# A change to a kernel

A Trainium2 kernel in raw Bass. Each change is traced through the code before it is run; then its result is given, and at the end why.

## The inputs

From the reference program:

~~~python
D_MODEL = 1024
BATCH = 1
SEQ = 512
DEPTH = 1
ATTN_HEADS = 8
ATTN_HEAD_DIM = 64
ATTN_V_DIM = 2 * ATTN_HEAD_DIM
ATTN_QBLOCK = 128
LAMBDA_BASE = 0.8
LAMBDA_SCALE = 0.6
LAMBDA_DECAY = 0.3
NUM_BUCKETS = 32
MAX_DISTANCE = 128
SSM_EXPAND = 2
D_INNER = SSM_EXPAND * D_MODEL
SSM_HEAD_DIM = 64
SSM_HEADS = D_INNER // SSM_HEAD_DIM
SSM_GROUPS = 8
SSM_HEADS_PER_GROUP = SSM_HEADS // SSM_GROUPS
D_STATE = 128
CONV_WIDTH = 4
SSM_CHUNK = 128
CONV_DIM = D_INNER + 2 * SSM_GROUPS * D_STATE
N_BRANCHES = 2
N_EXPERTS = 32
TOP_K = 4
D_EXPERT = D_MODEL
SWIGLU_LIMIT = 7.0
SWIGLU_ALPHA = 1.702
MOE_BLOCK = 128
RMS_EPS = 1e-6
SSM_EPS = 1e-5
Q_COLS = ATTN_HEADS * 2 * ATTN_HEAD_DIM
K_COLS = ATTN_HEADS * 2 * ATTN_HEAD_DIM
V_COLS = ATTN_HEADS * ATTN_V_DIM
Z_COLS = D_INNER
XBC_COLS = CONV_DIM
DT_COLS = SSM_HEADS
GATE_COLS = N_BRANCHES * D_MODEL
IN_COLS = Q_COLS + K_COLS + V_COLS + Z_COLS + XBC_COLS + DT_COLS + GATE_COLS
~~~

The reference program's inputs, by name, type and shape:

~~~text
x: float32 [1, 512, 1024]
g_mix: float32 [1, 1024]
w_in: float32 [1, 1024, 11296]
q_norm_g: float32 [1, 64]
k_norm_g: float32 [1, 64]
lambda_q1: float32 [1, 64]
lambda_k1: float32 [1, 64]
lambda_q2: float32 [1, 64]
lambda_k2: float32 [1, 64]
attn_sub_g: float32 [1, 128]
rel_bias: float32 [32, 8]
w_attn_o: float32 [1, 1024, 1024]
conv_w: float32 [1, 4, 4096]
conv_b: float32 [1, 4096]
dt_bias: float32 [1, 32]
a_log: float32 [1, 32]
d_skip: float32 [1, 32]
ssm_norm_g: float32 [1, 2048]
w_ssm_o: float32 [1, 2048, 1024]
w_out: float32 [1, 1024, 1024]
g_ffn: float32 [1, 1024]
w_router: float32 [1, 1024, 32]
b_router: float32 [1, 32]
w1: float32 [1, 32, 1024, 2048]
b1: float32 [1, 32, 2048]
w2: float32 [1, 32, 1024, 1024]
b2: float32 [1, 32, 1024]
~~~

## The kernel

This version passes the check below. Parts that the changes do not touch are left out, as marked.

~~~python
import math
from contextlib import ExitStack
import numpy as np
import concourse.bass as bass
from concourse import mybir
F32 = mybir.dt.float32
F32R = mybir.dt.float32r
I32 = mybir.dt.int32
U32 = mybir.dt.uint32
ALU = mybir.AluOpType
ACT = mybir.ActivationFunctionType
AX = mybir.AxisListType.X
P = 128
D = 1024
T = 512
KT = D // P
NT = T // P
# ... lines 18 to 25 left out
MRAW, MSPLIT = 3, 3
TILE_PIECES = 5
GRAW, GSPLIT = 2, 2
# ... lines 29 to 43 left out
E = 32
TOPK = 4
CAP, CS = 128, 64
# ... lines 47 to 50 left out
NB = E + NOV + 1
# ... lines 52 to 55 left out
PLACE = {"S": [("S", n) if m == 1 else ("B", n) for m, n in STEP],
         "B": [("B", 4 + n) if m == 1 else ("S", KT + n) for m, n in STEP]}
RAW, RAW_OV, SPLIT = 8, 6, 3
# ... lines 59 to 72 left out
W = 2 * D
# ... lines 74 to 100 left out
    def __init__(self, sem, per_step=1, unit=1, base=0):
        self.sem, self.per_step, self.unit = sem, per_step, unit
        self.first = base + (1 if unit == 1 else 0)
    def at(self, step, k):
        assert k > 0 or self.first or not isinstance(step, int) or step > 0
        return step * (self.per_step * self.unit) + (k * self.unit + self.first)
# ... lines 107 to 109 left out
class Again:
    def __init__(self, sem, base):
        self.sem, self.base = sem, base
    def at(self, n):
        return self.base + n
class Chain:
    def __init__(self, sem, per_step=0):
        self.sem, self.per_step, self.base, self.n = sem, per_step, 0, 0
# ... lines 118 to 120 left out
    def link(self, ins):
        self.n += 1
        ins.then_inc(self.sem, 1)
        at = self.base + self.n
        self.eng.wait_ge(self.sem, at if self.step is None else self.step * self.per_step + at)
    def end(self, steps=1):
        if self.step is not None:
            assert self.n == self.per_step, ("links per step", self.n, self.per_step)
        self.base += self.n * steps
        self.n = 0
class Arena:
    def __init__(self, tensor, size):
        self.t, self.size, self.at = tensor, size, 0
    def reset(self, at=0):
        self.at = at
# ... lines 136 to 152 left out
def decoder_layer(nc, x, small, consts, onehot_rows, gffn, rel_bias, par, w_mix, w_dt, w_tail, w_rt, w1, w2, b12,
                  tok_ids, pads, out):
    with ExitStack() as ctx:
        def sb(name, shape, dt=F32):
            return ctx.enter_context(nc.sbuf_tensor(name, shape, dt))
# ... lines 158 to 161 left out
        h2_rows = nc.dram_tensor("h2_rows", (T, D), F32, kind="Internal").ap()
# ... lines 163 to 170 left out
        bank = [ctx.enter_context(nc.psum_tensor(f"bank{b}", [P, 512], F32)) for b in range(8)]
# ... lines 172 to 176 left out
        keep = sb("keep", [P, 23552])
# ... lines 178 to 185 left out
        def cn(name, a=0, n=None):
            o, w = CONST[name]
            return cst[:, o + a:o + (w if n is None else a + n)]
        ident, tri, after, ones, block_ones = cn("ident"), cn("tri"), cn("after"), cn("ones"), cn("block")
# ... lines 190 to 254 left out
        dt_ready, dt_read, a_ready, cums_ready, decays_ready = (
            sem("dt_ready"), sem("dt_read"), sem("a_ready"), sem("cums_ready"), sem("decays_ready"))
        acum_ready, acum_out = Again(dt_read, 2), rows_in[0]
        dist_ready, dist_read, dist_out, lam_ready = sem("dist_ready"), sem("dist_read"), sem("dist_out"), sem("lam_ready")
# ... lines 259 to 281 left out
        dve_step, act_step = Chain(sem("dve_step")), Chain(sem("act_step"))
# ... lines 283 to 289 left out
        gffn_in, wrt_in, b12_in = Again(ident_in, 16), Again(wdt_in, 16), Again(small_in, 16)
        res_ready, wout_used, x1_ready = sem("res_ready"), sem("wout_used"), sem("x1_ready")
        x1T_ready, x1T_read, rstd_ready = Again(hT_banks, 2 * NT), Again(hT_read, 2 * NT), Again(rms_ready, NT)
        gw_ready, x1g_ready, h2_ready = Again(hlo_ready, NT), Again(hhi_ready, 2 * NT), Again(h_ready, NT)
        h2_out = [sem(f"h2_out{t}") for t in range(2)]
        logit_ready, mask_ready, pos_ready = sem("logit_ready"), sem("mask_ready"), sem("pos_ready")
        hot_ready, hot_used, table_ready, slots_ready = (sem("hot_ready"), sem("hot_used"), Again(dtp_ready, 1),
                                                         Again(dtp_read, 1))
        iota_ready, route_consts = Chain(sem("iota_ready")), sem("route_consts")
        total_ready, count_ready, order_ready, rank_ready, blocks_ready = (
# ... lines 300 to 306 left out
        hi_ready, lo_ready, b_used, s_used = sem("hi_ready"), sem("lo_ready"), sem("b_used"), sem("s_used")
        gather_b, gather_s = sig("gather_b", 1, 16), sig("gather_s", 1, 16)
        tx_ready, xh_ready, xl_ready = sig("tx_ready", 2), sig("xh_ready", 2), sig("xl_ready", 2)
        ta_ready, ah_ready, al_ready = sig("ta_ready", 2), sig("ah_ready", 2), sig("al_ready", 2)
        sl_ready, u_ready, act_ready, yrow_ready = (sig("sl_ready", 2), sig("u_ready", 2), sig("act_ready", 2),
                                                    sig("yrow_ready", 2))
        txs_ready, xsm_ready, tas_ready, as_ready = sig("txs_ready"), sig("xsm_ready"), sig("tas_ready"), sig("as_ready")
# ... lines 314 to 319 stand in the diff
        fin_in = [Again(x_in[t], 32) for t in range(NT)]
        cols_ready, hot_last = sem("cols_ready"), sem("hot_last")
# ... lines 322 to 325 left out
        mixT = keep[:, 0:12288].rearrange("p (a n) -> p a n", a=3 * KT)
# ... lines 327 to 330 left out
        wout_in = (Again(piece_in[0].sem, (HEADS * PIECES // MRAW + 2) * 16),
                   Again(piece_in[1].sem, (HEADS * PIECES // MRAW + 1) * 16),
                   Again(piece_in[2].sem, (HEADS * PIECES // MRAW + 1) * 16))
# ... lines 334 to 343 left out
        first = [big[:, 6 * W + n * W:7 * W + n * W] for n in range(SPLIT)]
        x1_buf = keep[:, 0:4096].rearrange("p (a n) -> p a n", a=NT)
        h2_buf = keep[:, 5632:7680].rearrange("p (a n) -> p a n", a=2)
# ... lines 347 to 349 left out
        gffn_sb, wrt_sb, onehot = lasting.take(D), lasting.take(KT, E), lasting.take(NT * TOPK, E)
        mv, mif, place, wgt, wsum, cnt, rank = (lasting.take(NT, 8), lasting.take(NT, TOPK), lasting.take(NT * TOPK),
# ... lines 352 to 354 left out
        NID = CAP + NT * TOPK + 1
        slot_no, entry1, row1 = yn[:, 0:CAP], yn[:, CAP:NID - 1], yn[:, NID - 1:NID]
        key_row0, key_col0, e_col = yn[:, NID:NID + E], yn[0:E, NID + E:NID + E + 1], yn[0:E, NID + E + 1:NID + E + 2]
        rt = Arena(keep, 9856)
        rt.reset(8704)
        slot_hot, lg = rt.take(2, TOPK * CAP), rt.take(NT, E)
        rt = Arena(keep, 11776)
        rt.reset(10240)
        id_hot, picked = rt.take(2, TOPK * E), rt.take(TOPK, E)
        iota_i, mask, before, total = rt.take(NID).bitcast(I32), rt.take(NT, E), rt.take(NT, E), rt.take(E)
        key_row, key_col, less, more_, place_hot = (rt.take(E), rt.take(1)[0:E], rt.take(E)[0:E], rt.take(E)[0:E],
# ... lines 366 to 379 left out
        mi = sb("mi", [P, NT, 8], U32)
        share = sb("share", [P, NT * TOPK])
        slots, rows = sb("slots", [CAP, NB], I32), sb("rows", [CAP, NB], I32)
        row_half, y_half_row, small_row = (sb(name, [P, E], I32) for name in ("row_half", "y_half_row", "small_row"))
        blk_exp = sb("blk_exp", [P, NB + 1], I32)
        ex = Arena(keep, 12288)
        ex.reset(5632)
# ... lines 387 to 392 stand in the diff
        w_lo = parts("w_lo", [P, SPLIT, W], big_base, 6 * W)
        x_hi, x_lo = parts("x_hi", [P, KT, P], keep_base, 12288), parts("x_lo", [P, KT, P], keep_base, 12288 + D)
        a_hi, a_lo = parts("a_hi", [P, KT, P], keep_base, 12288 + 2 * D), parts("a_lo", [P, KT, P], keep_base, 12288 + 3 * D)
        bias_hl = parts("bias_hl", [P, D + 512], keep_base, 4096)
        pick_b, pick_s = parts("pick_b", [P, P], keep_base, 17920), parts("pick_s", [P, P], keep_base, 17920 + P)
        small_mem = Arena(keep, 20480)
# ... lines 399 to 413 left out
        bias_ready = sem("bias_ready")
        x_rows = x.rearrange("a s d -> (a s) d")
        with nc.Block() as block:
# ... lines 417 to 495 left out
            def _(pool):
                prime(pool, seg_ready, xs_ready, gidx_ready, sidx_ready, pickb_ready, picks_ready, *spare_used[0:2])
                pool.wait_ge(decays_ready, 3)
                with pool.Fori(0, HEADS) as i:
# ... lines 500 to 502 left out
                    def make_seg(u):
                        pool.wait_ge(rows_in[u % 2].sem, rows_in[u % 2].at(i, u // 2 + 1))
                        of = seg_of[u % 2].rearrange("p k (h c) -> p k h c", h=2)
# ... lines 506 to 755 left out
            def _(dve):
# ... lines 757 to 777 left out
                def low(t):
                    r = (slice(None), slice(None), slice(t * P, (t + 1) * P))
                    dve.wait_ge(hhi_ready, 2 * (t + 1))
                    dve.tensor_tensor(h_lo[r], hT[r], h_hi[r].bitcast(F32), ALU.subtract).then_inc(hlo_ready, 1)
# ... lines 782 to 989 left out
            def _(pe):
# ... lines 991 to 1038 left out
                def project(j, n, k0=0, k1=KT):
# ... lines 1040 to 1042 left out
                    hi, lo = wm_hi[n % MSPLIT], wm_lo[n % MSPLIT]
# ... lines 1044 to 1067 left out
                def body(i, more):
                    def project_vz(t):
                        free_proj(i, 6 + t)
                        pe.wait_ge(plo_ready.sem, plo_ready.at(i, PIECES))
                        hi, lo = (w[:].rearrange("p (a b) -> p a b", a=KT) for w in (vz_hi, vz_lo))
# ... lines 1073 to 1229 left out
            def _(sp):
# ... lines 1231 to 1248 left out
                for t in range(NT):
                    if t:
                        sp.wait_ge(glo_ready.sem, glo_ready.at(0, N + 7 - t))
                    sp.dma_start(x1_buf[:, t], x_rows[t * P:(t + 1) * P, :]).then_inc(x_in[t], 16)
# ... lines 1253 to 1257 left out
                sp.dma_start(gffn_sb, gffn).then_inc(gffn_in.sem, 16)
                for n in range(SPLIT):
                    sp.dma_start(first[n], w1[0, n]).then_inc(first_in[n].sem, 16)
                sp.wait_ge(y_filled, 16 * HEADS)
                sp.wait_ge(glo_ready.sem, glo_ready.at(0, N + KT))
                for n in range(2):
                    r = slice(2 * E * n, 2 * E * n + E)
                    sp.dma_start(b12_raw[r, :].rearrange("e (a n) -> e a n", a=3), b12.rearrange(
                        "e (a h n) -> e a h n", a=3, h=2)[:, :, n, :]).then_inc(b12_in.sem, 16)
                sp.wait_ge(bias_ready, 2)
                sp.dma_start(raw[6], w1[0, 6]).then_inc(raw_in[6], 16)
                for n in (3, 4, 5):
                    sp.wait_ge(wout_used, n - 2)
# ... lines 1271 to 1276 stand in the diff
                def load(s, m, n, e):
                    if m == 1:
# ... lines 1279 to 1285 left out
                def freed(j, kind, p):
                    q = place_of(j, kind, p) - RAW
                    if q < 0 and isinstance(j, int) and j == 0:
                        if KT + q >= SPLIT:
                            sp.wait_ge(lo_ready, KT + q + 1)
# ... lines 1291 to 1300 left out
                    of, i = PLACE[before[0]][before[1]]
                    if before[0] == "B" and isinstance(n, int) and n == NPAIR:
                        of, i = "S", KT + before[1]
                    if of == "B":
                        sp.wait_ge(lo_ready, b_unit(n, i) + 1)
# ... lines 1306 to 1366 left out
            def _(pe):
                def piece(i, m, to, x, start, stop):
                    pe.wait_ge(glo_ready.sem, glo_ready.at(i, piece_count(i, m)))
                    hi, lo = g_hi[m % GSPLIT], g_lo[m % GSPLIT]
# ... lines 1371 to 1397 left out
                def residual(t, between):
# ... lines 1399 to 1415 left out
                    for k in range(KT):
# ... lines 1417 to 1424 left out
                        if k == KT - 1:
# ... lines 1426 to 1433 stand in the diff
                        for k in range(4):
                            c = (4 * half + k) * P
                            ins = pe.transpose(bank[4 + half][:, k * P:(k + 1) * P], x1_buf[:, t, c:c + P], ident)
                        ins.then_inc(x1T_ready.sem, 1)
# ... lines 1438 to 1445 left out
                def positions(t):
                    pe.wait_ge(mask_ready, t + 1)
                    to = bank[6][:, (NT + t) * E:(NT + t + 1) * E]
                    if t:
                        pe.matmul(to, ones, mask[:, 0] if t == 1 else before[:, t], start=True, stop=False)
                    pe.matmul(to, tri, mask[:, t], start=(t == 0), stop=True).then_inc(pos_ready, 1)
# ... lines 1452 to 1460 stand in the diff
                        turn(t)
                    elif k == 3:
# ... lines 1463 to 1483 stand in the diff
                    for half in range(2):
                        if not isinstance(b, int) or b > 0:
                            pe.wait_ge(al_ready.sem, al_ready.at(b - 1, half + 1))
                        for k in range(4):
                            c = (4 * half + k) * P
                            ins = pe.transpose(bank[6 + half][:, k * CAP:(k + 1) * CAP], xg[:, c:c + P],
                                               ident[0:CAP, 0:CAP])
                        ins.then_inc(tx_ready.sem, 1)
# ... lines 1492 to 1495 left out
                def turn_act_b(b, small):
                    for half in range(2):
# ... lines 1498 to 1500 left out
                        for k in range(4):
                            ins = pe.transpose(bank[6 + half][:, k * CAP:(k + 1) * CAP],
                                               act_rows[:, down_rows(4 * half + k)], ident[0:CAP, 0:CAP])
                        ins.then_inc(ta_ready.sem, 1)
                def turn_act_s(b, more):
                    pe.wait_ge(acts_ready.sem, acts_ready.at(b, 1))
                    if more:
                        pe.wait_ge(xl_ready.sem, xl_ready.at(b + 1, 2))
# ... lines 1509 to 1522 stand in the diff
                    for c in range(2):
                        pe.matmul(bank[2 * c][:], pick_s[:], bias_hl[:, c * 512:(c + 1) * 512], start=True, stop=False)
                def bias2_b(b):
                    pe.wait_ge(al_ready.sem, al_ready.at(b, 2))
                    for c in range(2):
                        r = slice(2 * E * c, 2 * E * (c + 1))
                        ins = pe.matmul(bank[4 + c][:], pick_b[r], bias_hl[r, D:D + 512], start=True, stop=False)
# ... lines 1530 to 1534 left out
                def gate_up_b(u, s, n, first=False):
                    pe.wait_ge(lo_ready, u + 1)
                    if first and n % 4 == 0:
                        pe.wait_ge(xh_ready.sem, xh_ready.at(0, n // 4 + 1))
                    hi, lo = x_hi[:, n], x_lo[:, n]
                    for x_part, w_part in ((hi, w_hi), (hi, w_lo), (lo, w_hi)):
                        if first and n % 4 == 0 and x_part is lo:
                            pe.wait_ge(xl_ready.sem, xl_ready.at(0, n // 4 + 1))
# ... lines 1543 to 1546 left out
                def down_b(u, s, n):
                    pe.wait_ge(lo_ready, u + 1)
                    for k in (2 * n, 2 * n + 1):
                        hi, lo = a_hi[:, k], a_lo[:, k]
# ... lines 1551 to 1570 left out
                def unit(j, kind, p):
                    m, n = STEP[p]
                    of, i = PLACE[kind][p]
# ... lines 1574 to 1606 left out
                        unit(j, "B", p)
                    turn_act_b(j + 1, True)
# ... lines 1609 to 1617 stand in the diff
                turn_x_s(0)
                turn_act_b(0, True)
# ... lines 1620 to 1670 left out
                def head_ov():
                    pe.wait_ge(part_ready, NADD)
                    for t in range(NT):
                        pe.wait_ge(ovhot_ready, t + 1)
                        for k in range(TOPK):
                            ins = pe.matmul(bank[7][0:CAP, 0:NOV + 1], ov_hot[:, k], ovid_hot[:, k],
# ... lines 1677 to 1684 stand in the diff
                    act.wait_ge(proj_done.sem, proj_done.at(HEADS, len(GATES)))
                    act.wait_ge(graw_in[m % GRAW].sem, graw_in[m % GRAW].at(i, landed_raw(i, m)))
                    act.activation(g_hi[m % GSPLIT][:].rearrange("p a b -> p (a b)"), graw[:, m % GRAW],
                                   ACT.Copy).then_inc(ghi_ready.sem, 1)
                def split_out(k, used):
                    of, landed_, n = wout_raw(k)
                    act.wait_ge(gpiece_used.sem, gpiece_used.at(0, used))
                    act.wait_ge(landed_.sem, n)
                    act.activation(wout_hi[k][:], of, ACT.Copy).then_inc(ghi_ready.sem, 1)
                def ahead(i, m):
# ... lines 1695 to 1700 left out
                    act.activation(g_hi[n % GSPLIT][:].rearrange("p a b -> p (a b)"), graw[:, n % GRAW],
                                   ACT.Copy).then_inc(ghi_ready.sem, 1)
                def split_mix(a, b):
                    for n in MIX_ORDER[a:b]:
                        act.activation(mix_hi[:, 2 * n:2 * n + 2], mixT[:, 2 * n:2 * n + 2], ACT.Copy).then_inc(
# ... lines 1706 to 1712 left out
                def body(i):
                    for j in range(2):
                        m = j * TILE_PIECES
                        for g in range(2):
                            act.wait_ge(attn_out_read.sem if g == 0 else ssm_out_read.sem,
                                        (attn_out_read if g == 0 else ssm_out_read).at(i, j))
                            if isinstance(i, int) and i == 0:
                                of = (spare_b, y_b)[g] if j == 0 else bank[g]
# ... lines 1721 to 1734 left out
                        act.activation(merged_hi[r].rearrange("p a b -> p (a b)"),
                                       mergedT[r].rearrange("p a b -> p (a b)"), ACT.Copy).then_inc(mhi_ready.sem, 1)
# ... lines 1737 to 1746 left out
                for t in range(NT):
# ... lines 1748 to 1753 left out
                    act.wait_ge(x1g_ready.sem, x1g_ready.at(t + 1))
                    h2 = h2_buf[:, t % 2]
                    act.activation(h2, h2, ACT.Copy, scale=ms).then_inc(h2_ready.sem, 1)
                    act.wait_ge(h2_ready.sem, h2_ready.at(t + 1))
                    act.dma_start(h2_rows[t * P:(t + 1) * P, :], h2).then_inc(h2_out[t % 2], 16)
                    if t == 1:
                        act.wait_ge(bias_scaled, 4)
                        for r in (0, 2 * E):
                            act.activation(bias_hl[r:r + E, :], b12_raw[r:r + E, :], ACT.Copy).then_inc(bias_hi_ready, 1)
                ch.end()
                def split_at(u, s, r, count):
                    act.wait_ge(raw_in[r], count * 16)
                    if not isinstance(u, int) or u >= SPLIT:
                        act.wait_ge(b_used, u - SPLIT + 1)
                    act.activation(w_hi[:, s], raw[r], ACT.Copy).then_inc(hi_ready, 1)
                def split(j, kind, p):
                    of, i = PLACE[kind][p]
                    assert of == "B"
                    split_at(b_unit(j, i), (KT + i) % SPLIT, slot_of(j, kind, p), landed(j, kind, p))
# ... lines 1773 to 1780 stand in the diff
                def silu_b(b):
                    act.wait_ge(b_used, b * 12 + KT)
# ... lines 1783 to 1789 left out
                def take_act_b(b):
                    for half in range(2):
                        act.wait_ge(ta_ready.sem, ta_ready.at(b, half + 1))
                        act.activation(a_hi[:, 4 * half:4 * half + 4, 0:CAP], turned(half), ACT.Copy).then_inc(
                            ah_ready.sem, 1)
                def take_act_s(b):
                    act.wait_ge(tas_ready.sem, tas_ready.at(b, 1))
                    act.activation(a_s.rearrange("p a b -> p (a b)"), bank[7][:], ACT.Copy).then_inc(as_ready.sem, 1)
                def take_y_b(b, stored):
# ... lines 1799 to 1801 left out
                    for c in range(2):
                        act.activation(y_rows[:, c * 512:(c + 1) * 512], bank[4 + c][0:CAP], ACT.Copy).then_inc(
                            yrow_ready.sem, 1)
                def take_y_s(b):
# ... lines 1806 to 1808 left out
                    act.activation(y_s, bank[4][:], ACT.Copy).then_inc(yrows_ready.sem, 1)
# ... lines 1810 to 1830 left out
                    step_s(j, True)
                    step_b(j)
# ... lines 1833 to 1841 stand in the diff
                take_x_s(0)
                pairs(act, body, True, False)
# ... lines 1844 to 1862 left out
            def _(dve):
                def split(i, m):
                    dve.wait_ge(ghi_ready.sem, ghi_ready.at(i, piece_count(i, m)))
                    if isinstance(i, int) and i * GSTEP + m >= KT * TILE_PIECES:
                        k = i * GSTEP + m - KT * TILE_PIECES
                        hi, lo = wout_hi[k][:], wout_lo[k][:]
                    else:
                        hi, lo = (w[m % GSPLIT][:].rearrange("p a b -> p (a b)") for w in (g_hi, g_lo))
                    of = wout_raw(m)[0] if isinstance(i, int) and i == KT // 2 else graw[:, m % GRAW]
                    dve.tensor_tensor(lo, of, hi.bitcast(F32), ALU.subtract).then_inc(glo_ready.sem, 1)
# ... lines 1873 to 1883 left out
                def body(i):
                    for j in range(2):
# ... lines 1886 to 1908 left out
                        dve.tensor_tensor(merged_lo[r].rearrange("p a b -> p (a b)"), merged,
                                          merged_hi[r].rearrange("p a b -> p (a b)").bitcast(F32),
                                          ALU.subtract).then_inc(mlo_ready.sem, 1)
# ... lines 1912 to 1920 left out
                iota_e = cn("iota_e")
                mif16 = mif.rearrange("p t k -> p (t k)")
                def residual(t):
                    dve.wait_ge(x_in[t], 32)
                    for half in range(2):
                        dve.wait_ge(res_ready, t + 1 + (half if t == NT - 1 else 0))
# ... lines 1927 to 1934 stand in the diff
                        dve.tensor_copy(x1T[:, 4 * half:4 * half + 4],
                                        bank[4 + half][:].rearrange("p (a b) -> p a b", a=4)).then_inc(x1T_read.sem, 1)
                def choose(t):
                    n = slice(TOPK * t, TOPK * (t + 1))
# ... lines 1939 to 1948 left out
                    dve.tensor_reduce(mask[:, t], onehot[:, n].rearrange("p k e -> p e k"), AX, ALU.add).then_inc(
# ... lines 1950 to 1953 left out
                    elif t:
                        dve.tensor_tensor(total, before[:, t], mask[:, t], ALU.add).then_inc(total_ready.sem, 1)
                def find_places(t):
                    n = slice(TOPK * t, TOPK * (t + 1))
                    if t >= 2:
                        dve.wait_ge(hot_used, t - 1)
# ... lines 1960 to 1965 stand in the diff
                    dve.tensor_tensor(slot_hot[:, t % 2].rearrange("p (k s) -> p k s", k=TOPK), bcast_mid(slot_no, TOPK),
                                      bcast_inner(place[:, n], CAP), ALU.is_equal).then_inc(hot_ready, 1)
                def table_out(of, c, done):
                    ch.link(dve.tensor_scalar(blank[:, 0:of.shape[1]], of, 0.0, EMPTY, ALU.is_equal, ALU.mult))
                    ch.link(dve.scalar_tensor_tensor(out=slots[:, c], in0=of, scalar=-1.0, in1=blank[:, 0:of.shape[1]],
                                                     op0=ALU.add, op1=ALU.add))
                    dve.tensor_scalar(rows[:, c], slots[:, c], 2, None, ALU.logical_shift_right).then_inc(done, 1)
# ... lines 1973 to 1979 left out
                for r in (0, 2 * E):
                    b1_up, b2_raw = b12_raw[r:r + E, 512:D], b12_raw[r:r + E, D:D + 512]
                    dve.tensor_scalar(b1_up, b1_up, 1.0, None, ALU.add).then_inc(bias_scaled, 1)
# ... lines 1983 to 1989 stand in the diff
                        for n, r in enumerate((0, 2 * E)):
                            dve.wait_ge(bias_hi_ready, 1 + n)
# ... lines 1992 to 2006 stand in the diff
                                                 op1=ALU.add))
                dve.tensor_scalar(place_hot, iota_e[0:E], block_col, None, ALU.is_equal).then_inc(order_ready.sem, 1)
                dve.tensor_tensor(wgt, mv[:, :, 0:TOPK], mv[:, :, 0:1].to_broadcast([P, NT, TOPK]),
                                  ALU.subtract).then_inc(wgt_ready, 1)
# ... lines 2011 to 2022 stand in the diff
                def split(j, kind, p):
# ... lines 2024 to 2037 stand in the diff
                    dve.wait_ge(b_used, b * 12 + KT)
# ... lines 2039 to 2068 left out
                def add_spread(n):
# ... lines 2070 to 2072 left out
                    dve.tensor_tensor(x1_buf[:, t, c], bank[SPREAD[n]][:], x1_buf[:, t, c], ALU.add).then_inc(part_ready, 1)
# ... lines 2074 to 2104 left out
                def last_places():
                    ch.start(dve)
                    dve.wait_ge(wexp_ready, 1)
                    dve.wait_ge(blocks_ready.sem, blocks_ready.at(1))
# ... lines 2109 to 2130 left out
                    ch.link(dve.tensor_tensor(ce, cnt, shift, ALU.add))
                    ch.link(dve.tensor_scalar(ov, ce, float(CAP), None, ALU.is_gt))
                    for j in range(2, MAXQ + 1):
                        ch.link(dve.scalar_tensor_tensor(out=ov, in0=ce, scalar=float(j * CAP), in1=ov, op0=ALU.is_gt,
                                                         op1=ALU.add))
                    ch.link(dve.tensor_reduce(many_f, ov, AX, ALU.add))
# ... lines 2137 to 2148 stand in the diff
                for kind, n in ADD_ORDER:
                    if kind == "C":
# ... lines 2151 to 2224 left out
            def _(pool):
# ... lines 2226 to 2231 left out
                def gather(n, b, table, at, idx, dst, src, ready, done):
                    if isinstance(at, int):
                        idx = table[:, at:at + 1]
                        pool.sem_inc(ready.sem, 1)
                    else:
                        pool.tensor_copy(idx, table[:, bass.ds(at, 1)]).then_inc(ready.sem, 1)
                        pool.wait_ge(ready.sem, ready.at(b, 1))
                    carry_waits(n, b)
                    pool.indirect_dma_start(dst, None, src, bass.IndirectOffsetOnAxis(ap=idx, axis=0),
                                            bounds_check=src.shape[0] - 1, oob_is_err=False).then_inc(done.sem, 16)
# ... lines 2242 to 2256 left out
                def gather_big(b, at):
                    if not isinstance(b, int) or b > 0:
                        pool.wait_ge(tx_ready.sem, tx_ready.at(b - 1, 2))
                    gather(0, b, rows, at, g_idx[:, 0:1], xg, h2_rows, gidx_ready, gather_b)
# ... lines 2261 to 2264 left out
                def pick_big(b, e):
                    if not isinstance(b, int) or b > 0:
                        pool.wait_ge(b_used, b * 12 - 3)
                    pool.tensor_copy(pick_b[:, 0:CAP], pick_rows[:, bass.ds(e, 1)].to_broadcast(
                        [P, CAP])).then_inc(pickb_ready.sem, 1)
# ... lines 2270 to 2293 left out
                pool.tensor_scalar(key_row0, cn("iota_e"), -1.0, None, ALU.mult)
                pool.tensor_scalar(e_col, row1[0:E], -1.0, None, ALU.add)
                ch.link(pool.tensor_scalar(key_col0, row1[0:E], -1.0, 1.0, ALU.mult, ALU.add))
                pool.memset(key_col0[0:1], float(4 * T * E))
                pool.memset(spare[:], 0.0)
# ... lines 2299 to 2315 stand in the diff
                gather_small(0, e_small)
                pick_small(0, e_small)
                gather_big(1, expert(2))
                pairs(pool, body, True, True)
                e_big, e_small, e_done = expert(2 * NPAIR), expert(2 * NPAIR + 1), expert(2 * NPAIR - 1)
                pool.wait_ge(tx_ready.sem, tx_ready.at(NPAIR, 2))
# ... lines 2322 to 2425 left out
~~~

## The check

Each version is built for the chip and then run in the instruction-level simulator with its race detector on. The run must end, and the outputs must be finite and agree with the reference within bounds. A version can fail by a data race, a semaphore race, a deadlock, NaN or inf, wrong values, a read of memory that it has not written, or a refusal by the build. The simulator fills memory that was never written with NaN and refuses most reads of bytes that still belong to an earlier tile.

## Change 1, to the kernel above

~~~diff
--- before.py
+++ after.py
@@ -314,6 +314,7 @@
         sls_ready, us_ready, acts_ready, yrows_ready = (sig("sls_ready"), sig("us_ready"), sig("acts_ready"),
                                                         sig("yrows_ready"))
         yout_b, yout_s = sig("yout_b", 1, 16), sig("yout_s", 1, 16)
+        rows_first, hotf_ready = Again(lam_ready, 2), Again(decays_ready, 3)
         gidx_ready, sidx_ready, pickb_ready, picks_ready = (sig("gidx_ready"), sig("sidx_ready"), sig("pickb_ready"),
                                                             sig("picks_ready"))
         bias_scaled, bias_hi_ready, rows_out = sem("bias_scaled"), sem("bias_hi_ready"), sem("rows_out")
@@ -387,6 +388,7 @@
         xg, act_rows, y_rows = (ex.take(D)[0:CAP] for _ in range(3))
         u_buf, s_buf = act_rows.rearrange("p (c n) -> p c n", c=2), ex.take(2, 512)[0:CAP]
         xg_s = ex.take(D)[:, 0:512]
+        xg_first, hot_first, place_first = keep[0:CAP, 20480:20480 + D], slot_hot[:, 0, 0:CAP], sb("place_first", [P, 1])
         act_s, y_s, s_s = (ex.take(512) for _ in range(3))
         fin = big[:, 0:NT * TOPK * D].rearrange("p (n d) -> p n d", n=NT * TOPK)
         w_hi = parts("w_hi", [P, SPLIT, W], big_base, 9 * W)
@@ -1271,6 +1273,7 @@
                     sp.dma_start(raw[n], w1[0, n]).then_inc(raw_in[n], 16)
                 sp.wait_ge(wout_used, 6)
                 sp.wait_ge(res_ready, NT + 1)
+                sp.wait_ge(tx_ready.sem, tx_ready.at(0, 2))
                 sp.dma_start(raw[7], w1[0, 7]).then_inc(raw_in[7], 16)
                 def expert(b):
                     return sp.value_load(blk_exp[0:1, bass.ds(b, 1)], min_val=0, max_val=E - 1)
@@ -1426,8 +1429,8 @@
                             ins.then_inc(res_ready, 1)
                         if between:
                             between(t - 1, k)
-                def turn(t):
-                    for half in range(2):
+                def turn(t, halves=(0, 1)):
+                    for half in halves:
                         pe.wait_ge(x1_ready, 2 * t + half + 1)
                         if t:
                             pe.wait_ge(x1T_read.sem, x1T_read.at(2 * (t - 1) + half + 1))
@@ -1452,9 +1455,10 @@
                 def fill_table(t):
                     pe.wait_ge(hot_ready, t + 1)
                     for k in range(TOPK):
-                        ins = pe.matmul(bank[7][0:CAP, 0:E], slot_hot[:, t % 2, k * CAP:(k + 1) * CAP],
-                                        id_hot[:, t % 2, k * E:(k + 1) * E], start=(t == 0 and k == 0),
-                                        stop=(t == NT - 1 and k == TOPK - 1))
+                        ins = pe.matmul(bank[7][0:CAP, E:2 * E] if t == NT - 1 else bank[7][0:CAP, 0:E],
+                                        slot_hot[:, t % 2, k * CAP:(k + 1) * CAP],
+                                        id_hot[:, t % 2, k * E:(k + 1) * E], start=(t in (0, NT - 1) and k == 0),
+                                        stop=(t >= NT - 2 and k == TOPK - 1))
                     ins.then_inc(hot_used if t < NT - 1 else table_ready.sem, 1)
                 def route(t, k):
                     if k == 1:
@@ -1463,21 +1467,49 @@
                         logits(t)
                     elif k == 5:
                         positions(t)
-                    elif k == 7:
+                    elif k == 7 and t < NT - 2:
                         fill_table(t)
+                def bias1_b(b):
+                    if not isinstance(b, int) or b > 0:
+                        pe.wait_ge(xl_ready.sem, xl_ready.at(b, 2))
+                    pe.wait_ge(pickb_ready.sem, pickb_ready.at(b, 1))
+                    for c in range(4):
+                        r = slice(2 * E * (c % 2), 2 * E * (c % 2 + 1))
+                        pe.matmul(bank[c][:], pick_b[r], bias_hl[r, (c // 2) * 512:(c // 2 + 1) * 512], start=True,
+                                  stop=False)
+                def first_rows():
+                    pe.wait_ge(h2_ready.sem, h2_ready.at(NT))
+                    pe.wait_ge(hotf_ready.sem, hotf_ready.at(1))
+                    for half in range(2):
+                        for k in range(4):
+                            c = (4 * half + k) * P
+                            pe.matmul(bank[4 + half][:, k * CAP:(k + 1) * CAP], h2_buf[:, (NT - 1) % 2, c:c + P],
+                                      hot_first, start=k == 0, stop=False)
+                    pe.wait_ge(gather_b.sem, gather_b.at(0, 1))
+                    for half in range(2):
+                        for k in range(4):
+                            c = (4 * half + k) * P
+                            ins = pe.matmul(bank[4 + half][:, k * CAP:(k + 1) * CAP], xg_first[:, c:c + P],
+                                            ident[0:CAP, 0:CAP], start=False, stop=k == 3)
+                        ins.then_inc(tx_ready.sem, 1)
                 residual(0, None)
                 for t in range(1, NT):
                     residual(t, route)
-                turn(NT - 1)
+                turn(NT - 1, (0,))
+                fill_table(NT - 2)
+                turn(NT - 1, (1,))
                 logits(NT - 1)
+                pe.wait_ge(bias_ready, 2)
+                bias1_b(0)
                 positions(NT - 1)
                 pe.wait_ge(total_ready.sem, total_ready.at(1))
-                pe.matmul(bank[4][:, 0:E], ones, total, start=True, stop=True)
-                pe.matmul(bank[4][0:E, 64:65], total, cn("ones", 0, 1), start=True, stop=True).then_inc(count_ready.sem, 1)
+                pe.matmul(bank[6][:, 256:256 + E], ones, total, start=True, stop=True)
+                pe.matmul(bank[6][0:E, 320:321], total, cn("ones", 0, 1), start=True, stop=True).then_inc(count_ready.sem, 1)
+                first_rows()
                 fill_table(NT - 1)
                 pe.wait_ge(order_ready.sem, order_ready.at(1))
-                pe.matmul(bank[4][:, 128:128 + E], cn("ones")[0:E], less, start=True, stop=True)
-                pe.matmul(bank[4][:, 192:192 + E], e_col.to_broadcast([E, P]), place_hot, start=True,
+                pe.matmul(bank[6][:, 384:384 + E], cn("ones")[0:E], less, start=True, stop=True)
+                pe.matmul(bank[6][:, 448:448 + E], e_col.to_broadcast([E, P]), place_hot, start=True,
                           stop=True).then_inc(rank_ready.sem, 1)
                 def turn_x_b(b):
                     pe.wait_ge(gather_b.sem, gather_b.at(b, 1))
@@ -1509,14 +1541,6 @@
                     for k in range(4):
                         ins = pe.transpose(bank[7][:, k * P:(k + 1) * P], act_s[:, down_rows(k)], ident)
                     ins.then_inc(tas_ready.sem, 1)
-                def bias1_b(b):
-                    if not isinstance(b, int) or b > 0:
-                        pe.wait_ge(xl_ready.sem, xl_ready.at(b, 2))
-                    pe.wait_ge(pickb_ready.sem, pickb_ready.at(b, 1))
-                    for c in range(4):
-                        r = slice(2 * E * (c % 2), 2 * E * (c % 2 + 1))
-                        pe.matmul(bank[c][:], pick_b[r], bias_hl[r, (c // 2) * 512:(c // 2 + 1) * 512], start=True,
-                                  stop=False)
                 def bias1_s(b):
                     pe.wait_ge(xsm_ready.sem, xsm_ready.at(b, 1))
                     pe.wait_ge(picks_ready.sem, picks_ready.at(b, 1))
@@ -1609,9 +1633,6 @@
                 def body(j):
                     step_s(j, True)
                     step_b(j)
-                pe.wait_ge(bias_ready, 2)
-                bias1_b(0)
-                turn_x_b(0)
                 for n in range(KT):
                     gate_up_b(n, n % SPLIT, n, True)
                 pe.wait_ge(gather_s.sem, gather_s.at(0, 1))
@@ -1677,8 +1698,10 @@
                                             start=(t == 0 and k == 0), stop=(t == NT - 1 and k == TOPK - 1))
                         ins.then_inc(ovhot_used if t < NT - 1 else ovtable_ready, 1)
                 overflow(pe, head_ov, body_ov)
-            def turned(half):
-                return bank[6 + half][:, 0:4 * CAP].rearrange("p (a b) -> p a b", a=4)
+            def turned(half, first=False):
+                return bank[(4 if first else 6) + half][:, 0:4 * CAP].rearrange("p (a b) -> p a b", a=4)
+            def is_first(b):
+                return isinstance(b, int) and b == 0
             @block.scalar
             def _(act):
                 def split(i, m):
@@ -1773,8 +1796,8 @@
                 def take_x_b(b):
                     for half in range(2):
                         act.wait_ge(tx_ready.sem, tx_ready.at(b, half + 1))
-                        act.activation(x_hi[:, 4 * half:4 * half + 4, 0:CAP], turned(half), ACT.Copy).then_inc(
-                            xh_ready.sem, 1)
+                        act.activation(x_hi[:, 4 * half:4 * half + 4, 0:CAP], turned(half, is_first(b)),
+                                       ACT.Copy).then_inc(xh_ready.sem, 1)
                 def take_x_s(b):
                     act.wait_ge(txs_ready.sem, txs_ready.at(b, 1))
                     act.activation(x_s.rearrange("p a b -> p (a b)"), bank[6][:], ACT.Copy).then_inc(xsm_ready.sem, 1)
@@ -1833,9 +1856,9 @@
                 for n in range(SPLIT):
                     act.wait_ge(first_in[n].sem, first_in[n].at(16))
                     act.activation(w_hi[:, n], first[n], ACT.Copy).then_inc(hi_ready, 1)
+                take_x_b(0)
                 act.wait_ge(wgt_ready, 1)
                 act.activation(wgt, wgt, ACT.Exp).then_inc(wexp_ready, 1)
-                take_x_b(0)
                 for n in range(SPLIT, KT):
                     split_at(n, n % SPLIT, n, 1)
                 silu_b(0)
@@ -1927,8 +1950,8 @@
                         c = slice(half * 512, (half + 1) * 512)
                         dve.tensor_tensor(x1_buf[:, t, c], bank[2 * (t % 2) + half][:], x1_buf[:, t, c],
                                           ALU.add).then_inc(x1_ready, 1)
-                def take_x1T(t):
-                    for half in range(2):
+                def take_x1T(t, halves=(0, 1)):
+                    for half in halves:
                         dve.wait_ge(x1T_ready.sem, x1T_ready.at(2 * t + half + 1))
                         if t:
                             dve.wait_ge(logit_ready, t)
@@ -1960,6 +1983,11 @@
                     dve.tensor_tensor(id_hot[:, t % 2].rearrange("p (k e) -> p k e", k=TOPK), onehot[:, n],
                                       bcast_inner(entry1[:, n], E), ALU.mult)
                     dve.wait_ge(pos_ready, t + 1)
+                    if t == NT - 1:
+                        ch.link(dve.tensor_tensor(place_first[:], bank[6][:, (NT + t) * E:(NT + t) * E + 1],
+                                                  mask[:, t, 0:1], ALU.mult))
+                        dve.tensor_scalar(hot_first, slot_no, place_first[:], None, ALU.is_equal).then_inc(
+                            hotf_ready.sem, 1)
                     ch.link(dve.tensor_tensor(picked, bcast_mid(bank[6][:, (NT + t) * E:(NT + t + 1) * E], TOPK),
                                               onehot[:, n], ALU.mult))
                     ch.link(dve.tensor_reduce(place[:, n], picked, AX, ALU.add))
@@ -1983,7 +2011,17 @@
                     dve.tensor_scalar(b2_raw, b2_raw, SWIGLU_ALPHA, None, ALU.mult).then_inc(bias_scaled, 1)
                 for t in range(1, NT):
                     residual(t)
-                    take_x1T(t)
+                    if t < NT - 1:
+                        take_x1T(t)
+                    else:
+                        take_x1T(t, (0,))
+                        dve.wait_ge(hot_used, NT - 1)
+                        table_out(bank[7][0:CAP, 0:1], slice(0, 1), rows_first.sem)
+                        take_x1T(t, (1,))
+                        dve.wait_ge(gffn_in.sem, gffn_in.at(16))
+                        dve.wait_ge(h2_out[t % 2], 16)
+                        dve.wait_ge(h2_ready.sem, h2_ready.at(t))
+                        dve.tensor_tensor(h2_buf[:, t % 2], x1_buf[:, t], gffn_sb, ALU.mult).then_inc(x1g_ready.sem, 1)
                     choose(t)
                     find_places(t)
                     if t == 1:
@@ -1992,15 +2030,13 @@
                             dve.tensor_tensor(bias_hl[r + E:r + 2 * E, :], b12_raw[r:r + E, :],
                                           bias_hl[r:r + E, :].bitcast(F32), ALU.subtract).then_inc(bias_ready, 1)
                 dve.wait_ge(count_ready.sem, count_ready.at(1))
-                ch.link(dve.scalar_tensor_tensor(out=key_row, in0=bank[4][:, 0:E], scalar=float(E), in1=key_row0,
+                ch.link(dve.scalar_tensor_tensor(out=key_row, in0=bank[6][:, 256:256 + E], scalar=float(E), in1=key_row0,
                                                  op0=ALU.mult, op1=ALU.add))
-                ch.link(dve.scalar_tensor_tensor(out=key_col, in0=bank[4][0:E, 64:65], scalar=float(E), in1=key_col0,
+                ch.link(dve.scalar_tensor_tensor(out=key_col, in0=bank[6][0:E, 320:321], scalar=float(E), in1=key_col0,
                                                  op0=ALU.mult, op1=ALU.add))
                 ch.link(dve.tensor_scalar(more_, key_row[0:E], key_col, None, ALU.is_gt))
                 ch.link(dve.tensor_reduce(rank_col, more_, AX, ALU.add))
-                dve.wait_ge(table_ready.sem, table_ready.at(1))
-                table_out(bank[7][0:CAP, 0:E], slice(0, E), slots_ready.sem)
-                dve.tensor_copy(cnt, bank[4][:, 0:E])
+                dve.tensor_copy(cnt, bank[6][:, 256:256 + E])
                 ch.link(dve.tensor_scalar(less, key_row[0:E], key_col, None, ALU.is_lt))
                 ch.link(dve.tensor_scalar(block_col, rank_col, float(NBIG), float(1 - 2 * NBIG), ALU.is_ge, ALU.mult))
                 ch.link(dve.scalar_tensor_tensor(out=block_col, in0=rank_col, scalar=2.0, in1=block_col, op0=ALU.mult,
@@ -2011,12 +2047,6 @@
                 def first_low(n):
                     dve.wait_ge(hi_ready, n + 1)
                     dve.tensor_tensor(w_lo[:, n], first[n], w_hi[:, n].bitcast(F32), ALU.subtract).then_inc(lo_ready, 1)
-                first_low(0)
-                dve.wait_ge(rank_ready.sem, rank_ready.at(1))
-                dve.tensor_copy(blk_exp[:, 0:E], bank[4][:, 192:192 + E]).then_inc(blocks_ready.sem, 1)
-                dve.tensor_copy(rank, bank[4][:, 128:128 + E])
-                first_low(1)
-                ch.end()
                 def split_at(u, s, r):
                     dve.wait_ge(hi_ready, u + 1)
                     dve.tensor_tensor(w_lo[:, s], raw[r], w_hi[:, s].bitcast(F32), ALU.subtract).then_inc(lo_ready, 1)
@@ -2024,14 +2054,14 @@
                     of, i = PLACE[kind][p]
                     assert of == "B"
                     split_at(b_unit(j, i), (KT + i) % SPLIT, slot_of(j, kind, p))
-                def low(b, hi, lo, ready, done):
+                def low(b, hi, lo, ready, done, first=False):
                     for half in range(2):
                         k = slice(4 * half, 4 * half + 4)
                         dve.wait_ge(ready.sem, ready.at(b, half + 1))
-                        dve.tensor_tensor(lo[:, k, 0:CAP], turned(half), hi[:, k, 0:CAP].bitcast(F32),
+                        dve.tensor_tensor(lo[:, k, 0:CAP], turned(half, first), hi[:, k, 0:CAP].bitcast(F32),
                                           ALU.subtract).then_inc(done.sem, 1)
                 def take_x_b(b):
-                    low(b, x_hi, x_lo, xh_ready, xl_ready)
+                    low(b, x_hi, x_lo, xh_ready, xl_ready, is_first(b))
                 def take_act_b(b):
                     low(b, a_hi, a_lo, ah_ready, al_ready)
                 def swiglu_b(b):
@@ -2137,12 +2167,24 @@
                     dve.tensor_copy(blk_exp[:, NB:NB + 1], many_f).then_inc(many_ready, 1)
                     ch.end()
                 take_x_b(0)
+                dve.wait_ge(rank_ready.sem, rank_ready.at(1))
+                dve.tensor_copy(rank, bank[6][:, 384:384 + E])
+                dve.tensor_copy(blk_exp[:, 0:E], bank[6][:, 448:448 + E]).then_inc(blocks_ready.sem, 1)
+                dve.wait_ge(table_ready.sem, table_ready.at(1))
+                ch.link(dve.tensor_copy(picked[0:CAP, 0], bank[7][0:CAP, 0:E]))
+                ch.link(dve.tensor_tensor(picked[0:CAP, 0], bank[7][0:CAP, E:2 * E], picked[0:CAP, 0], ALU.add))
+                table_out(picked[0:CAP, 0], slice(0, E), slots_ready.sem)
+                ch.end()
+                dve.wait_ge(slots_ready.sem, slots_ready.at(1))
                 for n, (to, of) in enumerate(SMALL_ROWS):
                     ins = dve.tensor_scalar(row_half[to], rows[of, 0:E], 2.0, float(n // 2), ALU.mult, ALU.add)
                 ins.then_inc(halves_ready, 1)
+                dve.wait_ge(lo_ready, 1)
+                first_low(1)
                 first_low(2)
                 for n in range(SPLIT, KT):
                     split_at(n, n % SPLIT, n)
+                dve.wait_ge(h2_out[1], 32)
                 swiglu_b(0)
                 pairs(dve, body, True, False)
                 step_s(NPAIR, False)
@@ -2299,17 +2341,23 @@
                 ch.link(pool.memset(key_row0[:, 0:1], float(4 * T * E)))
                 pool.tensor_copy(iota_i[:, 0:1], row1).then_inc(route_consts, 1)
                 pool.wait_ge(gffn_in.sem, gffn_in.at(16))
-                for t in range(NT):
+                for t in range(NT - 1):
                     pool.wait_ge(x1_ready, 2 * (t + 1))
                     if t >= 2:
                         pool.wait_ge(h2_out[t % 2], 16)
                     pool.tensor_tensor(h2_buf[:, t % 2], x1_buf[:, t], gffn_sb, ALU.mult).then_inc(x1g_ready.sem, 1)
+                pool.wait_ge(bias_ready, 2)
+                ch.link(pool.memset(xg_first, 0.0))
                 pool.wait_ge(res_ready, NT + 1)
                 pick_big(0, 0)
-                for t in range(2):
-                    pool.wait_ge(h2_out[t], 32)
+                pool.wait_ge(h2_out[0], 32)
+                pool.wait_ge(h2_out[1], 16)
+                pool.wait_ge(rows_first.sem, rows_first.at(1))
+                gather(0, 0, rows, 0, None, xg_first, h2_rows, gidx_ready, gather_b)
+                pool.wait_ge(hi_ready, 1)
+                pool.tensor_tensor(w_lo[:, 0], first[0], w_hi[:, 0].bitcast(F32), ALU.subtract).then_inc(lo_ready, 1)
+                pool.wait_ge(h2_out[1], 32)
                 pool.wait_ge(slots_ready.sem, slots_ready.at(1))
-                gather_big(0, 0)
                 pool.wait_ge(blocks_ready.sem, blocks_ready.at(1))
                 e_small = expert(1)
                 pool.wait_ge(halves_ready, 1)
~~~

### Trace

1. Hunks in order.
- New signals `rows_first = Again(lam_ready, 2)` and `hotf_ready = Again(decays_ready, 3)`.
- New `xg_first = keep[0:CAP, 20480:21504]`, `hot_first = slot_hot[:, 0, 0:CAP]` and `place_first`.
- SP waits `tx_ready.at(0, 2)` before the `raw[7]` load.
- `turn` takes halves. `fill_table` sends t=3 to `bank[7][:, 32:64]` as its own group, and `route` skips `fill_table(2)`.
- `bias1_b(0)` moves earlier. New `first_rows` builds block 0's transposed rows in banks 4 and 5. Count and rank outputs move from bank 4 to bank 6, columns 256 to 480.
- `turned(half, first)`. ACT runs `take_x_b(0)` before the Exp.
- DVE: `place_first`/`hot_first`, a partial `table_out` on column 0, the `h2_buf` product for t=3, and the table and rank reads moved after `take_x_b(0)`.
- Pool: memset and early gather into `xg_first`, `first_low(0)` moved here, `gather_big(0, 0)` removed.

2. Reused semaphores. Pool's first block has `pool.wait_ge(decays_ready, 3)`, which fits base 3, so `hotf_ready.at(1)` = 4 is met only by the new increment. The increments of `lam_ready` are left out.

3. `x1g_ready` gets three Pool increments, then one from DVE. Can the order invert? DVE first waits `h2_ready.at(3)`, which ACT gives only after `x1g_ready.at(3)`. It also waits `h2_out[1] >= 16`, which frees `h2_buf[:, 1]` from tile 1's store. The counts stay unambiguous.

4. Bank 7, partial table. PE runs `turn(3,(0,))`, `fill_table(2)`, `turn(3,(1,))`.
- `fill_table(2)` needs `hot_ready >= 3`, from `find_places(2)`, which DVE issues before `residual(3)`.
- `hot_used` reaches 3, DVE reads `bank[7][:, 0:1]`, and its links complete before `take_x1T(3,(1,))`.
- `fill_table(3)` waits `hot_ready >= 4`, later on DVE, so its write follows that read.
- Its `start=True` clears bits only. The Trainium skill, PSUM — Partial Sum Buffer, says the unwritten bytes keep their data, so columns 0:32 survive for the later sum.

5. `first_rows` accumulation. Only k=0 per bank has `start=True`. k=1..3 find cleared bits in disjoint columns and overwrite. The second pass adds. Between the passes no other matmul touches banks 4 and 5. The DVE reads of banks 4 and 5 in `take_x1T(3)` precede `hotf_ready`. `h2_ready.at(4)` covers the `h2_buf` read.

`place_first` = pos × mask is 0 for unrouted tokens. `tri` and the base of `slot_no` are left out. The existing comparison of `place` against `slot_no` suggests both are 1-based, which would make 0 match nothing.

6. `hot_first` aliases `slot_hot[:, 0]`, last read by `fill_table(2)`. DVE waited `hot_used >= 3` earlier, which closes the overwrite. `find_places(3)` writes `slot_hot[:, 1]`, disjoint from it.

7. The gather. Is a store to `h2_rows` in flight while the gather reads it?
- Pool waits `h2_out[0] >= 32` (tiles 0 and 2) and `h2_out[1] >= 16` (tile 1).
- ACT issues the tile-3 store after `h2_ready.at(4)`, and nothing orders it against the gather.
- The source operand is the whole `h2_rows`, but the indices come from the partial table and name only rows 0..383. Empty slots get `EMPTY`, meant for `bounds_check` with `oob_is_err=False`, onto the memset zeros.
- The bytes actually read are therefore disjoint from rows 384..511. The Trainium skill does not say whether a detector tracks the declared source or the touched rows, so this stays a risk.
- `h2_out[1] >= 16` stays sound: tile 3's store needs the DVE product, which waited for 16.
- The later rewrite of `rows[:, 0:E]` follows `xh_ready`, `tx_ready` and `gather_b`, which closes it against the index read.

8. `lo_ready`. Pool gives count 1. DVE waits `lo_ready >= 1` before `first_low(1)`, so counts 2 and 3 follow in order. Pool's operands are all in SBUF. `first[0]` is covered through `hi_ready >= 1`, which follows ACT's `first_in[0]` wait.

9. Bank 6 while DVE reads it. The PE count matmuls write `bank[6][:, 256:288]` and `bank[6][0:E, 320:321]` after `positions(3)` and `total_ready.at(1)`.
- `total_ready` is incremented in `choose(3)` (`tensor_tensor(total, before[:, t], mask[:, t])`), which runs before `find_places(3)`.
- PE issues `positions(3)`, which increments `pos_ready` to 4, waits `total_ready` (already given), and issues the two matmuls into bank 6 at once.
- DVE is released by the same `pos_ready >= 4`. It reads `bank[6][:, 224:225]` for `place_first`, then `bank[6][:, 224:256]` for `picked`.
- Does any wait hold the count matmuls until those reads end, or the reads until the matmuls end? The PE lines between them hold only `total_ready`. DVE waits `count_ready` only after the loop.
- A TensorE write and VectorE reads therefore fall in the same bank on all quadrants, unordered. The Trainium skill, PSUM — Partial Sum Buffer, states this collides even at disjoint columns.
- Before the change these matmuls went to bank 4, whose reads had finished, so the conflict is new.
- The branch above `elif t:` is left out (lines 1950 to 1953). `total` must hold all four masks, and the printed increment is in `choose`, so it precedes the reads.

10. Bank 6, second pair. The rank matmuls wait `order_ready.at(1)`, incremented by `place_hot` after `tensor_copy(cnt, bank[6]...)` and three links on DVE. The later DVE reads wait `rank_ready`. `turn_x_s(0)` needs `gather_s`, which follows `blocks_ready`, placed on the last bank-6 read. These close.

11. Deadlock check.
- `bias1_b(0)` needs `pick_big(0,0)`, after `res_ready >= 5`, given in `residual(3)` earlier on PE.
- Its writes to banks 0..3 follow `logits(3)`, hence `x1_ready >= 8`.
- The gather's `carry_waits` is left out.
- SP's `tx_ready.at(0,2)` depends on nothing SP issues afterwards among the printed lines.
- DVE `take_x_b(0)` needs `xh_ready` from ACT, now ahead of the `wgt_ready` wait. `table_ready` and `rank_ready` come from PE before `gate_up_b`.
- No cycle shows. `ch.end()` moved later, and its assertion applies only to stepped chains.

12. Weighing. The strongest fault is step 9: the count matmuls into `bank[6]` run unordered against DVE's reads of `bank[6]` in `find_places(3)`. Both are released by the same event, so they lack ordering on every schedule. The gather against the tile-3 store in step 7 is only possible and is of the same class. If the detector tracked bytes rather than banks, and touched rows rather than the declared source, the version could pass. The forecast is a data race, a PSUM bank conflict on bank 6.

Verdict before the run: it fails with a data race (chance of passing: 22 in 100).

### Result

The version failed with a data race.

~~~text
PsumBankConflict: PSUM bank conflict (core 0): DVE READ(bank6) and the earlier PE WRITE(bank6) both use PSUM bank 6, partitions 0-31, and nothing orders them: the earlier instruction is PE instruction #3778 and engine DVE is only synchronized with PE instructions through #3777.
Prior Instruction I-4750 :  PE Matmult wait:S[dist_ready]>=2 out=[dt.float32@bank6_set+256:[[512, 128], [1, 32]]] in=[dt.float32@keep_set+11025:[[23552, 128], [1, 32]], dt.float32@cst_set+384:[[721, 128], [1, 128]]] start_tensor_calc=True stop_tensor_calc=True tile_size=(128, 128) tile_position=(0, 0) 
Current Instruction I-6735 : DVE TensorTensor wait:S[pos_ready]>=4 out=[dt.float32@place_first_set:[[1, 128], [1, 1]]] in=[dt.float32@bank6_set+224:[[512, 128], [1, 1]], dt.float32@keep_set+10865:[[23552, 128], [1, 1]]] op=AluOpType.mult  update:S[dve_step]++1
~~~

## Trying a fix

Step 9 found it: Matmult I-4750 is the first count matmul (`bank6_set+256`), and TensorTensor I-6735, released by `pos_ready` 4, reads `bank6_set+224` for `place_first`. PE must wait for `hot_ready` 4, after both that read and the `picked` read.

~~~diff
--- before.py
+++ after.py
@@ -1504,4 +1504,5 @@
                 positions(NT - 1)
                 pe.wait_ge(total_ready.sem, total_ready.at(1))
+                pe.wait_ge(hot_ready, NT)
                 pe.matmul(bank[6][:, 256:256 + E], ones, total, start=True, stop=True)
                 pe.matmul(bank[6][0:E, 320:321], total, cn("ones", 0, 1), start=True, stop=True).then_inc(count_ready.sem, 1)
~~~

The linked bank 6 reads precede the `hot_ready` increment in `find_places(3)`, and DVE asks for `count_ready` only after the loop, so the wait closes the conflict without a cycle. The later rank pair already has `order_ready`. The main risk is a hidden second fault: the early gather against the unfinished tile-3 store if a whole declared source is tracked, or the new aliases in `keep`. This leaves a pass somewhat more likely than not. Chance of passing: 62 in 100.

The patched version passed the check.

The run confirms that the wait on `hot_ready` closes the bank 6 conflict without a deadlock; the patched version was not run on a chip. It cures the fault. "PE must wait for `hot_ready` 4" is too strong: a bank with no pending reader would also do. The wait gives up an overlap: `first_rows` now waits for all of `find_places(3)`, not just `hotf_ready`. The wait and count matmuls could likely follow `first_rows()`.

## Why change 1 failed

The rule is stated by the message and by the Trainium skill, PSUM — Partial Sum Buffer: two engines in one bank and quadrant need ordering even at disjoint columns. The `picked` read of bank 6 also stood in the original kernel, safe from the counts because they went to bank 4.

By that page a chip is harmed when the accesses overlap: status 1004 and wrong read data.

The trace in hindsight. The forecast before the first run was right, and step 9 decided it.

Step 9 left the branch above `elif t:` open; the message settles that the `total_ready` wait does not order the pair. Step 12's doubt about byte or bank tracking is settled: the checker tracks bank and partitions. Step 7's doubt is settled for this check: the patched version keeps the whole `h2_rows` as the gather's source, still with no printed wait for tile 3's store, and passed; `carry_waits` is left out. Step 12 is wrong that both accesses are released by the same event: the DVE read waits for `pos_ready` 4, while the count matmul waits for `total_ready` and its turn in PE's queue. The message prints the two waits on different semaphores. Steps 2, 5, 7 and 11 rested on left-out lines (`lam_ready`, `slot_no`, `EMPTY`, `carry_waits`); the passing run showed no fault from them.

To carry over. When a raw Bass change moves a matmul output into spare columns of another PSUM bank, list each DVE or ACT access to that bank in the quadrants that the matmul writes. Check that a semaphore orders each one against the moved matmul itself, not only against the matmul before it.
